# A change to a kernel

A Trainium2 kernel in Tile. Each change is traced through the code before it is run; then its result is given, and at the end why.

## The inputs

From the reference program:

~~~python
D_MODEL = 1024
BATCH = 1
SEQ = 256
DEPTH = 2
BLOCK_Q = 128
ROPE_THETA = 500000.0
ROPE_FRAC = 4
HA = 4
DA = 128
HB = 4
DB = 128
KV_LATENT = 256
HI = 8
DI = 64
TOPK_MAX = 256
HC = 4
DC = 64
DCV = 128
D_FF = 2816
CONV_W = 3
ALPHA = (2 * DEPTH) ** 0.25
BETA = (8 * DEPTH) ** -0.25
LN_EPS = 1e-5
RMS_EPS = 1e-6
IN_WIDTHS = (HA * DA, HA * DA, HA * DA, HA,
             HB * DB, KV_LATENT, HI * DI, DI, HI,
             HC * 2 * DC, HC * 2 * DC, HC * DCV)
D_IN = sum(IN_WIDTHS)
kernel_name = 'fox_dsa_diff_gated_hybrid'
_drawn_inputs = setup_inputs
def setup_inputs(seed: int = 0) -> dict:
    key = jax.random.key(seed)
    ks = jax.random.split(key, 26)
    f32 = jnp.float32
    def nrm(k, shape, fan_in, gain=1.0):
        return jax.random.normal(k, shape, f32) * (gain * fan_in ** -0.5)
    def gain_vec(k, shape):
        return 1.0 + 0.02 * jax.random.normal(k, shape, f32)
    def small(k, shape):
        return 0.02 * jax.random.normal(k, shape, f32)
    x = jax.random.normal(ks[0], (BATCH, SEQ, D_MODEL), f32)
    offs = jax.random.randint(ks[1], (BATCH, 1), 0, SEQ, dtype=jnp.int32)
    positions = offs + jnp.arange(SEQ, dtype=jnp.int32)[None, :]
    b_f = jnp.linspace(2.0, 6.0, HA, dtype=f32)[None, :] + 0.1 * jax.random.normal(ks[4], (DEPTH, HA), f32)
    return {
        'x': x,
        'positions': positions,
        'ln_in_g': gain_vec(ks[2], (D_MODEL,)),
        'ln_in_b': small(ks[3], (D_MODEL,)),
        'w_in': nrm(ks[5], (DEPTH, D_MODEL, D_IN), D_MODEL),
        'b_f': b_f,
        'kv_norm_g': gain_vec(ks[6], (DEPTH, KV_LATENT)),
        'w_ukv': nrm(ks[7], (DEPTH, KV_LATENT, 2 * DB), KV_LATENT),
        'lam_qk': 0.1 * jax.random.normal(ks[8], (DEPTH, 4, DC), f32),
        'diff_norm_g': gain_vec(ks[9], (DEPTH, DCV)),
        'w_gate': nrm(ks[10], (DEPTH, D_MODEL, 3 * D_MODEL), D_MODEL),
        'w_br_a': nrm(ks[11], (DEPTH, HA * DA, D_MODEL), HA * DA, BETA),
        'w_br_b': nrm(ks[12], (DEPTH, HB * DB, D_MODEL), HB * DB, BETA),
        'w_br_c': nrm(ks[13], (DEPTH, HC * DCV, D_MODEL), HC * DCV, BETA),
        'w_out': nrm(ks[14], (DEPTH, D_MODEL, D_MODEL), D_MODEL, BETA),
        'ln1_g': gain_vec(ks[15], (DEPTH, D_MODEL)),
        'ln1_b': small(ks[16], (DEPTH, D_MODEL)),
        'w_up': nrm(ks[17], (DEPTH, D_MODEL, 2 * D_FF), D_MODEL),
        'conv_w': nrm(ks[18], (DEPTH, CONV_W, D_FF), CONV_W),
        'conv_b': small(ks[19], (DEPTH, D_FF)),
        'w_down': nrm(ks[20], (DEPTH, D_FF, D_MODEL), D_FF, BETA),
        'ln2_g': gain_vec(ks[21], (DEPTH, D_MODEL)),
        'ln2_b': small(ks[22], (DEPTH, D_MODEL)),
    }
def setup_inputs(seed=0):
    import zlib
    import numpy as np
    out = dict(_drawn_inputs(seed))
    spreads = {}
    factors = {'kv_norm_g': 8.0, 'lam_qk': 8.0, 'diff_norm_g': 8.0, 'conv_b': 8.0}
    for name, (base, spread) in spreads.items():
        noise = np.random.default_rng([zlib.crc32(name.encode()), seed]).standard_normal(out[name].shape)
        drawn = base * np.exp(spread * noise) if base else spread * noise
        out[name] = __import__('jax').numpy.asarray(drawn.astype(out[name].dtype))
    for name, factor in factors.items():
        out[name] = (out[name] * factor).astype(out[name].dtype)
    return out
~~~

## The kernel

This version passes the check below. Parts that the changes do not touch are left out, as marked.

~~~python
import math
from contextlib import ExitStack
import numpy as np
import concourse.bass as bass
import concourse.tile as tile
from concourse import mybir
from concourse._compat import with_exitstack
F32 = mybir.dt.float32
R32 = mybir.dt.float32r
BF16 = mybir.dt.bfloat16
I32 = mybir.dt.int32
AF = mybir.ActivationFunctionType
ALU = mybir.AluOpType
AX = mybir.AxisListType
P = 128
D = 1024
KD = D // P
S = 256
DEPTH = 2
TOPK = 64
LATENT = 256
D_FF = 2816
NPAIR = D_FF // 256
NFT = D_FF // P
ALPHA = (2 * DEPTH) ** 0.25
LN_EPS = 1e-5
RMS_EPS = 1e-6
OFF = dict(aq=0, ak=512, av=1024, af=1536, bq=1540, bc=2052, biq=2308, bik=2820,
           biw=2884, cq=2892, ck=3404, cv=3916)
NG1 = 332
MASKED = -1.0e38
PICKED = -3.0e38
PICK_T = -2.0e38
C_ID, C_TRI, C_M01, C_INVF, C_COL, C_BM, C_W = 0, 128, 256, 512, 528, 534, 538
HL_BUFS = 16
RAW_BUFS = 4
# ... lines 37 to 39 left out
SM_BUFS = 28
# ... lines 41 to 59 left out
    def add(n, kts, cols=512, k0=0):
        step = 2 if cols <= 512 else 1
        for k in range(k0, k0 + kts, step):
            plan.append((n, k, step, cols))
# ... lines 64 to 86 left out
class Stream:
    def __init__(self, nc, ve, sc, clocks, flat, raw_pool, hl_pool, plan):
        self.nc, self.flat, self.raw_pool, self.hl_pool = nc, flat, raw_pool, hl_pool
        self.ve, self.sc, self.clocks = ve, sc, clocks
        self.hold = False
# ... lines 92 to 94 left out
        for (_, _, kts, cols) in plan:
            n = kts * cols
            c = len(self.chunks)
            self.chunks.append((off, n))
            off += P * n
# ... lines 100 to 104 left out
    def dma(self):
        if self.next_dma < len(self.chunks):
            c = self.next_dma
            off, n = self.chunks[c]
            t = self.raw_pool.tile([P, 1024], F32, name=f"raw{c}", tag="raw")
            src = bass.AP(tensor=self.flat.tensor, offset=off, ap=[[n, P], [1, n]])
            self.nc.sync.dma_start(t[:, :n], src)
            self.dma_clk = max(self.dma_clk, self.split_at.get(c - RAW_BUFS, 0)) + 1600
            self.clocks.done[t.name] = self.dma_clk + 2000
            self.raw[c] = t
            self.next_dma += 1
    def split(self, lo=None):
        i = self.next_split
        if i >= len(self.items):
            return
        c, q, w = self.items[i]
        t = self.hl_pool.tile([P, 2, 512], R32, name=f"hl{i}", tag="hl")
        r = self.raw[c][:, q:q + w]
        clk = self.clocks.clk
        clk["ACT"] = max(clk["ACT"], self.free_at.get(i - HL_BUFS, 0))
        self.sc.activation(t[:, 0, :w], r, AF.Copy)
        (lo or self.ve).tensor_tensor(t[:, 1, :w], r, t[:, 0, :w].bitcast(F32), ALU.subtract)
        self.hl[i] = t
        self.next_split += 1
        if i + 1 == len(self.items) or self.items[i + 1][0] != c:
            del self.raw[c]
            self.split_at[c] = clk["DVE"]
            self.dma()
    def take(self):
        t = self.hl[self.used]
        self.used += 1
        return t
    def free(self, n=1):
        for _ in range(n):
            del self.hl[self.freed]
            self.free_at[self.freed] = self.clocks.clk["PE"]
            self.freed += 1
        self.refill(2 * n)
    def refill(self, most, lo=None):
        while not self.hold and most > 0 and self.next_split < self.freed + HL_BUFS and self.next_split < len(self.items):
            self.split(lo)
            most -= 1
class Clocks:
    def __init__(self):
        self.clk = dict(PE=0.0, DVE=0.0, ACT=0.0, POOL=0.0)
        self.done = {}
# ... lines 151 to 166 left out
    def note(self, eng, op, args, kw):
        aps = [x for x in list(args) + list(kw.values()) if isinstance(x, bass.AP)]
        if not aps:
            return
        out = aps[0]
# ... lines 172 to 179 left out
    def now(self, eng):
        return max(self.clk[eng], self.clk["PE"])
class Engine:
    def __init__(self, real, key, clocks):
        self.real, self.key, self.clocks = real, key, clocks
    def __getattr__(self, op):
        f = getattr(self.real, op)
        def call(*args, **kw):
            f(*args, **kw)
            self.clocks.note(self.key, op, args, kw)
        return call
class Tasks:
    def __init__(self, clocks):
        self.live = []
        self.att = 0
        self.clocks = clocks
    def add(self, g):
        self.live.append(g)
    def tick(self, idle=0):
        self.clocks.clk["PE"] += idle
        for g in list(self.live):
            try:
                next(g)
            except StopIteration:
                self.live.remove(g)
    def until(self, cond):
        n = 0
        while not cond():
            self.tick(300)
            n += 1
            assert n < 2000
def par(*gens):
    gens = list(gens)
    while gens:
        for g in list(gens):
            try:
                next(g)
            except StopIteration:
                gens.remove(g)
        if gens:
            yield
@with_exitstack
def tile_hybrid(ctx: ExitStack, tc: tile.TileContext, a: dict, out: bass.AP):
    nc = tc.nc
    clocks = Clocks()
    ve, sc = Engine(nc.vector, "DVE", clocks), Engine(nc.scalar, "ACT", clocks)
    pe, gp = Engine(nc.tensor, "PE", clocks), Engine(nc.gpsimd, "POOL", clocks)
    cpool = ctx.enter_context(tc.tile_pool(name="cpool", bufs=1))
    rawp = ctx.enter_context(tc.tile_pool(name="rawp", bufs=RAW_BUFS))
    hlp = ctx.enter_context(tc.tile_pool(name="hlp", bufs=HL_BUFS))
    hp = ctx.enter_context(tc.tile_pool(name="hp", bufs=1))
    op = ctx.enter_context(tc.tile_pool(name="op", bufs=3))
    s4 = ctx.enter_context(tc.tile_pool(name="s4", bufs=S4_BUFS))
    s2 = ctx.enter_context(tc.tile_pool(name="s2", bufs=S2_BUFS))
    s1 = ctx.enter_context(tc.tile_pool(name="s1", bufs=S1_BUFS))
    ss = ctx.enter_context(tc.tile_pool(name="ss", bufs=SM_BUFS))
    accp = ctx.enter_context(tc.tile_pool(name="accp", bufs=4, space=bass.MemoryType.PSUM))
    attp = ctx.enter_context(tc.tile_pool(name="attp", bufs=4, space=bass.MemoryType.PSUM))
    ctx.enter_context(tc.manual_schedule())
    T = Tasks(clocks)
    plan, downs = stream_plan()
    W = Stream(nc, ve, sc, clocks, a["w"], rawp, hlp, plan * DEPTH)
    uid = [0]
    def nm(s):
        uid[0] += 1
        return f"{s}_{uid[0]}"
    def acc():
        return accp.tile([P, 512], F32, name=nm("acc"), tag="acc")
    def att():
        while T.att >= 4:
            yield
        T.att += 1
        return attp.tile([P, 512], F32, name=nm("att"), tag="att")
    def att_free():
        T.att -= 1
    def t4(shape, dt=F32, n="t4"):
        return s4.tile(shape, dt, name=nm(n), tag="s4")
    def t2(shape, dt=F32, n="t2"):
        return s2.tile(shape, dt, name=nm(n), tag="s2")
    def small(shape, n="sm"):
        return ss.tile(shape, F32, name=nm(n), tag="sm")
    def t1(shape, n, dt=F32):
        return s1.tile(shape, dt, name=nm(n), tag="s1")
    def bc_load(t, src, n, off=0):
        gp.dma_start(t, bass.AP(tensor=src.tensor, offset=off, ap=[[0, P], [1, n]]))
    def ready(eng, *aps, slack=0):
        while any(clocks.done.get(x.name, 0) > clocks.now(eng) + slack for x in aps):
            yield
    def mm(o, l, r, start, stop=True):
        pe.matmul(o, l, r, start=start, stop=stop, skip_group_check=True)
    def mm3(o, lh, ll, rh, rl, start, stop):
        mm(o, lh, rh, start, False)
        mm(o, ll, rh, False, False)
        mm(o, lh, rl, False, stop)
    h = [[hp.tile([P, 512], F32, name=f"h{t}{q}") for q in range(2)] for t in range(2)]
    cst = cpool.tile([P, C_W], F32, name="cst")
    posi = cpool.tile([P, 2], I32, name="posi")
    xv = a["x"].rearrange("o (t p) d -> p (o t) d", p=P)
    for t in range(2):
        for q in range(2):
            nc.sync.dma_start(h[t][q], xv[:, t, 512 * q:512 * q + 512])
    sc.dma_start(posi, a["positions"].rearrange("o (t p) -> p (o t)", p=P))
    sc.dma_start(cst, a["cst"])
    for _ in range(RAW_BUFS):
        W.dma()
    lng = hp.tile([P, D], F32, name="lng0", tag="lng")
    lnb = hp.tile([P, D], F32, name="lnb0", tag="lnb")
    bc_load(lng, a["ln_in_g"], D)
    bc_load(lnb, a["ln_in_b"], D)
    bf = cpool.tile([P, DEPTH, 4], F32, name="bf")
    kvg = cpool.tile([P, DEPTH, LATENT], F32, name="kvg")
    lamq = t2([P, DEPTH, 256], n="lamq")
    nlam = cpool.tile([P, DEPTH], F32, name="nlam")
    dg = cpool.tile([P, DEPTH, P], F32, name="dg")
    convp = cpool.tile([P, DEPTH, NFT, 4], F32, name="convp")
    bc_load(bf, a["b_f"], DEPTH * 4)
    bc_load(kvg, a["kv_norm_g"], DEPTH * LATENT)
    bc_load(lamq, a["lam_qk"], DEPTH * 256)
    bc_load(dg, a["diff_norm_g"], DEPTH * P)
    gp.dma_start(convp, a["convp"])
    ident = cst[:, C_ID:C_ID + P]
    tri = cst[:, C_TRI:C_TRI + P]
    negid = cpool.tile([P, P], BF16, name="negid")
    m01 = cpool.tile([P, 256], BF16, name="m01")
    m38 = cpool.tile([P, 256], F32, name="m38")
    ones = cpool.tile([P, P], F32, name="ones")
    half_pi = cpool.tile([P, 1], F32, name="half_pi")
    mhalf = cpool.tile([P, 8], F32, name="mhalf")
    ve.memset(ones, 1.0)
    ve.memset(half_pi, math.pi / 2)
    ve.memset(mhalf, -0.5)
    ve.tensor_scalar(negid, ident, MASKED, None, ALU.mult)
    ve.tensor_copy(m01, cst[:, C_M01:C_M01 + 256])
    ve.tensor_scalar(m38, cst[:, C_M01:C_M01 + 256], MASKED, None, ALU.mult)
    posf = cpool.tile([P, 2], F32, name="posf")
    ang = cpool.tile([P, 2, 16], F32, name="ang")
    rn = cpool.tile([P, 2, 16], F32, name="rn")
    cc16 = cpool.tile([P, 2, 32], F32, name="cc16")
    sn16 = cpool.tile([P, 2, 32], F32, name="sn16")
    cc8 = cpool.tile([P, 2, 16], F32, name="cc8")
    sn8 = cpool.tile([P, 2, 16], F32, name="sn8")
    rope_tab = {16: (cc8, sn8), 32: (cc16, sn16)}
    def rotary_tables():
        ve.tensor_copy(posf, posi)
        for t in range(2):
            ve.tensor_scalar(ang[:, t, :], cst[:, C_INVF:C_INVF + 16], posf[:, t:t + 1], None, ALU.mult)
        ve.tensor_scalar(rn, ang, 1.0 / (2 * math.pi), 12582912.0, ALU.mult, ALU.add)
        ve.tensor_scalar(rn, rn, 12582912.0, None, ALU.subtract)
        c1 = 6.28125
        c2 = float(np.float32(np.float32((2 * math.pi - c1) * 2 ** 20).astype(np.int64) / 2.0 ** 20))
        c3 = float(np.float32(2 * math.pi - c1 - c2))
        for c in (c1, c2, c3):
            ve.scalar_tensor_tensor(ang, rn, -c, ang, ALU.mult, ALU.add)
        ve.tensor_scalar(ang, ang, 3.1415925, -3.1415925, ALU.min, ALU.max)
        sc.activation(sn16[:, :, 16:32], ang, AF.Sin)
        ve.scalar_tensor_tensor(ang, ang, -1.0, ang, ALU.mult, ALU.min)
        sc.activation(cc16[:, :, 0:16], ang, AF.Sin, bias=half_pi)
        ve.tensor_scalar(sn16[:, :, 0:16], sn16[:, :, 16:32], -1.0, None, ALU.mult)
        ve.tensor_copy(cc16[:, :, 16:32], cc16[:, :, 0:16])
        for q in range(2):
            ve.tensor_copy(cc8[:, :, 8 * q:8 * q + 8], cc16[:, :, 0:16:2])
            ve.tensor_copy(sn8[:, :, 8 * q:8 * q + 8], sn16[:, :, 16 * q:16 * q + 16:2])
    def lambdas():
        for l in range(DEPTH):
            lam_init = 0.8 - 0.6 * math.exp(-0.3 * l)
            lpr = t1([P, 2, 64], "lpr")
            lsum = small([P, 2], "lsum")
            lq = lamq[:, l, :].rearrange("p (a b c) -> p a b c", a=2, b=2)
            ve.tensor_tensor(lpr, lq[:, :, 0, :], lq[:, :, 1, :], ALU.mult)
            ve.tensor_reduce(lsum, lpr, AX.X, ALU.add)
            sc.activation(lsum, lsum, AF.Exp)
            ve.scalar_tensor_tensor(nlam[:, l:l + 1], lsum[:, 1:2], lam_init, lsum[:, 0:1],
                                    ALU.subtract, ALU.subtract)
            ve.tensor_scalar(dg[:, l, :], dg[:, l, :], 1.0 - lam_init, None, ALU.mult)
    def new_hT():
        return (hp.tile([P, KD, S], R32, name=nm("hTh"), tag="hTh"),
                hp.tile([P, KD, S], R32, name=nm("hTl"), tag="hTl"))
    def ln_half(tb, q, st, bank=None):
        hs = h[tb][q]
        if bank is not None:
            ve.scalar_tensor_tensor(hs, hs, ALPHA, bank, ALU.mult, ALU.add)
        ve.bn_stats(st[:, q, :], hs)
    def ln_apply(tb, st, g, b):
        mv = small([P, 2], "mv")
        ve.bn_aggr(mv, st)
        ve.tensor_scalar(mv[:, 1:2], mv[:, 1:2], LN_EPS, None, ALU.add)
        rs = small([P, 1], "rs")
        gp.tensor_tensor(rs, mv[:, 1:2], mhalf[:, :1], ALU.pow)
        y = h[tb]
        for q in range(2):
            ve.scalar_tensor_tensor(y[q], y[q], mv[:, 0:1], g[:, 512 * q:512 * q + 512], ALU.subtract, ALU.mult)
        for q in range(2):
            ve.scalar_tensor_tensor(y[q], y[q], rs, b[:, 512 * q:512 * q + 512], ALU.mult, ALU.add)
    def transpose4(dst, src, n=4):
        for i in range(n):
            pe.transpose(dst[:, i * P:(i + 1) * P], src[:, i * P:(i + 1) * P], ident)
    def split_out(hi, lo, src):
        sc.activation(hi, src, AF.Copy)
        ve.tensor_tensor(lo, src, hi.bitcast(F32), ALU.subtract)
    def ln_tail(tb, st, hT, g, b, flag):
        ln_apply(tb, st, g, b)
        for q in range(2):
            yield from ready("PE", h[tb][q])
            bk = yield from att()
            transpose4(bk, h[tb][q])
            split_out(hT[0][:, 4 * q:4 * q + 4, tb * P:(tb + 1) * P],
                      hT[1][:, 4 * q:4 * q + 4, tb * P:(tb + 1) * P],
                      bk.rearrange("p (k t) -> p k t", k=4))
            att_free()
        flag.add(tb)
    def unit_x(lhs, kts, ncols):
        bk = [acc(), acc()]
        for k in range(kts):
            w = W.take()
            for tb in range(2):
                lh, ll = lhs(k, tb)
                mm3(bk[tb][:, :ncols], lh, ll, w[:, 0, :ncols], w[:, 1, :ncols], k == 0, k == kts - 1)
                T.tick()
            W.free()
        return bk
    def unit_x_tbfirst(lhs, kts, ncols, ready=None):
        bk = [acc(), acc()]
        ws = [W.take() for _ in range(kts)]
        for tb in range(2):
            if ready:
                T.until(lambda: tb in ready)
            for k in range(kts):
                lh, ll = lhs(k, tb)
                mm3(bk[tb][:, :ncols], lh, ll, ws[k][:, 0, :ncols], ws[k][:, 1, :ncols], k == 0, k == kts - 1)
                if tb == 1:
                    W.free()
                T.tick()
        return bk
    def unit_w(hT, bks):
        for k in range(KD):
            w = W.take()
            for i in range(4):
                o = bks[i // 2][:, (i % 2) * 256:(i % 2) * 256 + 256]
                l = w[:, :, i * P:(i + 1) * P]
                first = k == 0 and i % 2 == 0
                mm(o, l[:, 0, :], hT[0][:, k, :], first, False)
                mm(o, l[:, 1, :], hT[0][:, k, :], False, False)
                mm(o, l[:, 0, :], hT[1][:, k, :], False, k == KD - 1)
                if i % 2:
                    T.tick()
            W.free()
    def rope(s, H, rot):
        cc, sn = rope_tab[rot]
        hf = rot // 2
        x = s.rearrange("p t (h d) -> p t h d", h=H)
        u = t1([P, 2, H, rot], "ru")
        v = t1([P, 2, H, rot], "rv")
        def b(tab):
            return tab.unsqueeze(2).broadcast_to([P, 2, H, tab.shape[-1]])
        ve.tensor_tensor(u, x[:, :, :, 0:rot], b(cc), ALU.mult)
        ve.tensor_tensor(v[:, :, :, 0:hf], x[:, :, :, hf:rot], b(sn[:, :, 0:hf]), ALU.mult)
        ve.tensor_tensor(v[:, :, :, hf:rot], x[:, :, :, 0:hf], b(sn[:, :, hf:rot]), ALU.mult)
        ve.tensor_tensor(x[:, :, :, 0:rot], u, v, ALU.add)
    def layer(l, hT, hflag):
        F = {}
        wu = t2([P, 2, 256], n="wu")
        gp.dma_start(wu, a["w_ukv"][l])
        lhs = lambda k, tb: (hT[0][:, k, tb * P:(tb + 1) * P], hT[1][:, k, tb * P:(tb + 1) * P])
        def evac(bk, ncols=512):
            s = t4([P, 2, ncols])
            for tb in range(2):
                sc.activation(s[:, tb, :], bk[tb][:, :ncols], AF.Copy)
            return s
        def task_g1(g1):
            ssq = small([P, 2], "ssq")
            junk = t2([P, LATENT])
            for tb in range(2):
                sc.activation(junk, g1[:, tb, :LATENT], AF.Square, accum_out=ssq[:, tb:tb + 1])
            ve.tensor_scalar(ssq, ssq, 1.0 / LATENT, RMS_EPS, ALU.mult, ALU.add)
            rr = small([P, 2], "rr")
            gp.tensor_tensor(rr, ssq, mhalf[:, :2], ALU.pow)
            ki = g1[:, :, 256:320]
            rope(ki, 1, 16)
            kd = t2([P, 2, 2, 64])
            for q in range(2):
                ve.tensor_copy(kd[:, :, q, :], ki)
            biw = small([P, 2, 8], "biw")
            ve.tensor_scalar(biw, g1[:, :, 320:328], 8 ** -0.5, None, ALU.mult)
            F["biw"] = biw
            kvn = t2([P, 2, LATENT])
            for tb in range(2):
                ve.scalar_tensor_tensor(kvn[:, tb, :], g1[:, tb, :LATENT], rr[:, tb:tb + 1],
                                        kvg[:, l, :], ALU.mult, ALU.mult)
            z = small([P, 2, 4], "z")
            e = small([P, 2, 4], "e")
            u = small([P, 2, 4], "u")
            d = small([P, 2, 4], "d")
            lf = small([P, 2, 4], "lf")
            ve.tensor_tensor(z, g1[:, :, 328:332],
                             bf[:, l, :].unsqueeze(1).broadcast_to([P, 2, 4]), ALU.add)
            ve.scalar_tensor_tensor(e, z, -1.0, z, ALU.mult, ALU.min)
            sc.activation(e, e, AF.Exp)
            wul = t4([P, 2, 2, 256], R32)
            split_out(wul[:, 0], wul[:, 1], wu)
            yield from ready("DVE", e)
            ve.tensor_scalar(u, e, 1.0, None, ALU.add)
            ve.tensor_scalar(d, u, 1.0, None, ALU.subtract)
            ve.tensor_tensor(d, e, d, ALU.subtract)
            sc.activation(e, u, AF.Ln)
            ve.reciprocal(u, u)
            ve.tensor_tensor(d, d, u, ALU.mult)
            ve.tensor_tensor(e, e, d, ALU.add)
            ve.scalar_tensor_tensor(lf, z, 0.0, e, ALU.min, ALU.subtract)
            lf16 = small([P, 2, 16], "lf16")
            ve.tensor_copy(lf16.rearrange("p t (h j) -> p t h j", j=4),
                           lf.unsqueeze(3).broadcast_to([P, 2, 4, 4]))
            yield from ready("PE", kvn, kd, lf16)
            bk = yield from att()
            for k in range(2):
                for tb in range(2):
                    pe.transpose(bk[:, k * 256 + tb * P:k * 256 + tb * P + P], kvn[:, tb, k * P:(k + 1) * P], ident)
            bi = yield from att()
            for tb in range(2):
                pe.transpose(bi[:, tb * P:(tb + 1) * P], kd[:, tb].rearrange("p a b -> p (a b)"), ident)
            c16 = bi[0:16, 256:512]
            mm(c16[:, 0:P], lf16[:, 0, :], tri, False)
            mm(c16[:, P:256], lf16[:, 0, :], ones, False)
            mm(c16[:, P:256], lf16[:, 1, :], tri, False)
            yield from ready("ACT", bk, bi)
            kvT = t4([P, 2, 2, 256], R32)
# ... lines 505 to 515 left out
            augR = t4([16, 4, 256], R32, "augR")
            col = lambda i: cst[0:16, C_COL + i:C_COL + i + 1]
            ve.tensor_copy(chr_, c16)
            ve.tensor_copy(ch, chr_.bitcast(F32))
            ve.tensor_tensor(cl, c16, ch, ALU.subtract)
            att_free()
            ve.tensor_scalar(t_, ch, col(0), col(2), ALU.mult, ALU.add)
# ... lines 523 to 525 left out
            for q in range(4):
                ve.tensor_scalar(augR[:, q, :], ch, cst[0:16, C_BM + q:C_BM + q + 1], None, ALU.mult)
            F["aug"] = (augL, augR)
            yield from ready("PE", kvT, wul)
            bk = yield from att()
            for tb in range(2):
                for k in range(2):
                    ts = slice(tb * P, (tb + 1) * P)
                    mm3(bk[:, tb * 256:tb * 256 + 256], kvT[:, 0, k, ts], kvT[:, 1, k, ts],
                        wul[:, 0, k, :], wul[:, 1, k, :], tb == 0 and k == 0, True)
            yield from ready("ACT", bk)
            kv = t2([P, 2, 256])
# ... lines 538 to 540 left out
            vb = cpool.tile([P, 2, P], F32, name=nm("vb"), tag="vb")
# ... lines 542 to 545 left out
            for tb in range(2):
                pe.transpose(bk[:, tb * P:(tb + 1) * P], kv[:, tb, 0:P], ident)
            yield from ready("ACT", bk)
            kbT = cpool.tile([P, 256], F32, name=nm("kbT"), tag="kbT")
            sc.activation(kbT, bk[:, 0:256], AF.Copy)
            att_free()
            F["kbT"] = kbT
        def task_rope_T(s, H, rot, scale, key):
            yield from ready("DVE", s)
            rope(s, H, rot)
            yield from ready("PE", s)
            o = t4([P, 4, 256])
            def job(tb):
                bk = yield from att()
                transpose4(bk, s[:, tb, :])
                yield from ready("ACT", bk)
                sc.activation(o[:, :, tb * P:(tb + 1) * P], bk.rearrange("p (k t) -> p k t", k=4),
                              AF.Copy, scale=scale)
                att_free()
            yield from par(job(0), job(1))
            F[key] = o
        def need(*keys):
            while any(k not in F for k in keys):
                yield
            for k in keys:
                yield from ready("PE", *(F[k] if isinstance(F[k], tuple) else (F[k],)))
        def task_index():
# ... lines 573 to 578 left out
            def job(qb, hs):
                kw = P * (qb + 1)
                bk = yield from att()
                for n, i in enumerate(hs):
                    o = 64 * (i % 2)
                    mm(bk[:, n * kw:(n + 1) * kw], qiT[o:o + 64, i // 2, qb * P:(qb + 1) * P],
                       kiT[o:o + 64, 0:kw], n == 0)
                yield from ready("ACT", bk)
# ... lines 587 to 602 left out
            sb0 = cpool.tile([P, P], BF16, name=nm("sb0"), tag="sb0")
            sb1 = cpool.tile([P, 256], BF16, name=nm("sb1"), tag="sb1")
            ve.scalar_tensor_tensor(sb0, s0, PICK_T, m01[:, P:256], ALU.is_gt, ALU.add)
            ve.scalar_tensor_tensor(sb1, s1, PICK_T, m01, ALU.is_gt, ALU.add)
            F["sel"] = (sb0, sb1)
        def softmax4(emit, p0, p1, rinv, norm=True):
            def job(qb, ms):
                kw = P * (qb + 1)
# ... lines 611 to 629 left out
        def emit_causal(bk, qb, nmap):
            if qb == 0:
                mm(bk.rearrange("p (n k) -> p n k", n=4), negid,
                   m01[:, P:256].unsqueeze(1).broadcast_to([P, 4, P]), True)
            else:
                v = bk.rearrange("p (n k) -> p n k", n=2)
                mm(v[:, :, P:256], negid, m01[:, P:256].unsqueeze(1).broadcast_to([P, 2, P]), True)
        def transpose_p(p0, p1, q0, q1):
            def job(src, dst, eng):
                bk = yield from att()
                for m in range(4):
                    pe.transpose(bk[:, m * P:(m + 1) * P], src[:, m, :], ident)
                yield from ready("ACT" if eng == 0 else "DVE", bk)
                v = bk.rearrange("p (m t) -> p m t", m=4)
                if eng == 0:
                    sc.activation(dst, v, AF.Copy)
                else:
                    ve.tensor_copy(dst, v)
                att_free()
            yield from par(job(p0, q0[:, :, 0:P], 0), job(p1[:, :, 0:P], q0[:, :, P:256], 1),
                           job(p1[:, :, P:256], q1, 0))
        def pv(q0, q1, vals, key):
            oT = op.tile([P, 2, 4, 256], R32, name=nm("oT"), tag="oT")
            def job(m0):
                bk = yield from att()
                for n in range(2):
                    m = m0 + n
                    mm(bk[:, n * 256:n * 256 + 256], vals(0, m), q0[:, m, :], n == 0)
                    mm(bk[:, n * 256 + P:n * 256 + 256], vals(1, m), q1[:, m, :], False)
                yield from ready("ACT", bk)
                split_out(oT[:, 0, m0:m0 + 2, :], oT[:, 1, m0:m0 + 2, :],
                          bk.rearrange("p (n t) -> p n t", n=2))
                att_free()
            yield from par(job(0), job(2))
            F[key] = oT
        def task_B():
            yield from need("sel", "qbT", "kbT", "vb")
            qbT, kbT, vb, sel = F["qbT"], F["kbT"], F["vb"], F["sel"]
            def emit(bk, qb, ms):
                kw = P * (qb + 1)
                mm(bk.rearrange("p (n k) -> p n k", n=len(ms)), negid,
                   sel[qb].unsqueeze(1).broadcast_to([P, len(ms), kw]), True)
                for n, m in enumerate(ms):
                    mm(bk[:, n * kw:(n + 1) * kw], qbT[:, m, qb * P:(qb + 1) * P], kbT[:, 0:kw], False)
            yield from attend(emit, lambda kb, m: vb[:, kb, :], "oB")
        def attend(emit, vals, key):
            p0 = t2([P, 4, P], n="p0")
            p1 = t4([P, 4, 256], n="p1")
            rinv = small([P, 2, 4], "rinv")
            yield from softmax4(emit, p0, p1, rinv)
            yield from ready("PE", p0, p1)
            q0 = t4([P, 4, 256], n="q0")
            q1 = t2([P, 4, P], n="q1")
            yield from transpose_p(p0, p1, q0, q1)
            yield from ready("PE", q0, q1)
            yield from pv(q0, q1, vals, key)
        def task_A():
            yield from need("qaT", "kaT", "av", "aug")
            qaT, kaT, av = F["qaT"], F["kaT"], F["av"]
            augL, augR = F["aug"]
            def emit(bk, qb, ms):
                kw = P * (qb + 1)
                emit_causal(bk, qb, len(ms))
                mm(bk.rearrange("p (n k) -> p n k", n=len(ms)), augL[:, qb * P:(qb + 1) * P],
                   augR[:, ms[0]:ms[0] + len(ms), 0:kw], False)
                for n, m in enumerate(ms):
                    mm(bk[:, n * kw:(n + 1) * kw], qaT[:, m, qb * P:(qb + 1) * P], kaT[:, m, 0:kw], False)
            yield from attend(emit, lambda kb, m: av[:, kb, m * P:(m + 1) * P], "oA")
        def task_C():
            yield from need("qcT", "kcT", "cv")
# ... lines 700 to 702 left out
            for c in range(2):
                def emit(bk, qb, ms):
                    kw = P * (qb + 1)
                    emit_causal(bk, qb, len(ms))
                    for n, m in enumerate(ms):
                        mm(bk[:, n * kw:(n + 1) * kw],
                           qcT[64 * c:64 * c + 64, m, qb * P:(qb + 1) * P],
                           kcT[64 * c:64 * c + 64, m, 0:kw], False)
                p0 = a0 if c == 0 else t2([P, 4, P], n="p0")
                p1 = a1 if c == 0 else t4([P, 4, 256], n="p1")
                rinv = small([P, 2, 4], "rinv")
                yield from softmax4(emit, p0, p1, rinv, norm=c == 0)
            ve.tensor_scalar(rinv, rinv, nlam[:, l:l + 1], None, ALU.mult)
            for qb, (pp, aa) in enumerate(((p0, a0), (p1, a1))):
                for m in range(4):
# ... lines 718 to 724 left out
            oc = t4([P, 2, 512], n="oc")
            ssq = small([P, 2, 4], "css")
            rr = small([P, 2, 4], "crr")
            def job(qb):
                bk = yield from att()
                for m in range(4):
                    o = bk[:, m * P:(m + 1) * P]
                    mm(o, q0[:, m, qb * P:(qb + 1) * P], cv[:, 0, m * P:(m + 1) * P], m == 0)
                    if qb:
                        mm(o, q1[:, m, :], cv[:, 1, m * P:(m + 1) * P], False)
                yield from ready("ACT", bk)
                for m in range(4):
                    sc.activation(oc[:, qb, m * P:(m + 1) * P], bk[:, m * P:(m + 1) * P], AF.Square,
                                  accum_out=ssq[:, qb, m:m + 1])
                ve.tensor_scalar(ssq[:, qb, :], ssq[:, qb, :], 1.0 / P, RMS_EPS, ALU.mult, ALU.add)
                gp.tensor_tensor(rr[:, qb, :], ssq[:, qb, :], mhalf[:, :4], ALU.pow)
                yield from ready("DVE", rr)
                for m in range(4):
                    ve.scalar_tensor_tensor(oc[:, qb, m * P:(m + 1) * P], bk[:, m * P:(m + 1) * P],
                                            rr[:, qb, m:m + 1], dg[:, l, :], ALU.mult, ALU.mult)
                att_free()
            yield from par(job(0), job(1))
            yield from ready("PE", oc)
            oT = op.tile([P, 2, 4, 256], R32, name=nm("oT"), tag="oT")
            def job2(qb):
                bk = yield from att()
                transpose4(bk, oc[:, qb, :])
                yield from ready("ACT", bk)
                split_out(oT[:, 0, :, qb * P:(qb + 1) * P], oT[:, 1, :, qb * P:(qb + 1) * P],
                          bk.rearrange("p (n t) -> p n t", n=4))
                att_free()
            yield from par(job2(0), job2(1))
            F["oC"] = oT
        sc.preload_act_table_set("natural_log_exp_and_others")
        bk = unit_x_tbfirst(lhs, KD, 512, hflag)
        T.add(task_rope_T(evac(bk), 4, 32, 128 ** -0.5, "qbT"))
        bk = unit_x(lhs, KD, NG1)
# ... lines 762 to 771 left out
        F["cv"] = evac(unit_x(lhs, KD, 512))
        for key, scale in (("qaT", 128 ** -0.5), ("kaT", 1.0)):
            bks = [acc(), acc()]
            unit_w(hT, bks)
            t = t4([P, 4, 256])
            for i in range(2):
                sc.activation(t[:, 2 * i:2 * i + 2, :], bks[i].rearrange("p (n t) -> p n t", n=2),
                              AF.Copy, scale=scale)
            F[key] = t
        T.add(task_A())
        F["av"] = evac(unit_x(lhs, KD, 512))
        lng = hp.tile([P, D], F32, name=nm("lng"), tag="lng")
        lnb = hp.tile([P, D], F32, name=nm("lnb"), tag="lnb")
        bc_load(lng, a["ln1_g"], D, l * D)
        bc_load(lnb, a["ln1_b"], D, l * D)
        mrg = [None, None]
        def gate():
            bk = unit_x(lhs, KD, 512)
            g = t4([P, 2, 512], n="gs")
            for tb in range(2):
                sc.activation(g[:, tb, :], bk[tb], AF.Sigmoid)
            return g
        def branch(key):
            T.until(lambda: key in F)
            oT = F[key]
            return unit_x(lambda k, tb: (oT[:, 0, k, tb * P:(tb + 1) * P], oT[:, 1, k, tb * P:(tb + 1) * P]),
                          4, 512)
        for key in ("oB", "oA"):
            for nh in range(2):
# ... lines 801 to 806 left out
                else:
                    for tb in range(2):
                        ve.tensor_tensor(g[:, tb, :], g[:, tb, :], bk[tb], ALU.mult)
                    gp.tensor_tensor(mrg[nh], mrg[nh], g, ALU.add)
        gc = [gate(), gate()]
        mT = [None, None]
        def task_merge(nh, bk):
            m = mrg[nh]
            mT[nh] = op.tile([P, 2, 4, 256], R32, name=nm("mT"), tag="oT")
# ... lines 816 to 818 left out
            for tb in range(2):
                yield from ready("PE", m)
                b2 = yield from att()
                transpose4(b2, m[:, tb, :])
                yield from ready("ACT", b2)
                split_out(mT[nh][:, 0, :, tb * P:(tb + 1) * P], mT[nh][:, 1, :, tb * P:(tb + 1) * P],
                          b2.rearrange("p (n t) -> p n t", n=4))
                att_free()
            F[f"mT{nh}"] = 1
        for nh in range(2):
            bk = branch("oC")
            T.add(task_merge(nh, bk))
        ob = [[acc(), acc()], [acc(), acc()]]
        T.until(lambda: "mT0" in F)
        for nh in range(2):
            for k in range(4):
                w = W.take()
                for tb in range(2):
                    ts = slice(tb * P, (tb + 1) * P)
                    mm3(ob[nh][tb], mT[0][:, 0, k, ts], mT[0][:, 1, k, ts], w[:, 0, :], w[:, 1, :], k == 0, False)
                    T.tick()
                W.free()
        T.until(lambda: "mT1" in F)
        ws = [[W.take() for k in range(4)] for nh in range(2)]
        hT1, flag1 = new_hT(), set()
        for tb in range(2):
            ts = slice(tb * P, (tb + 1) * P)
            st = small([P, 2, 6], "bst")
            for nh in range(2):
                for k in range(4):
                    w = ws[nh][k]
                    mm3(ob[nh][tb], mT[1][:, 0, k, ts], mT[1][:, 1, k, ts], w[:, 0, :], w[:, 1, :], False, k == 3)
                    if tb:
                        W.free()
                    T.tick()
                ln_half(tb, nh, st, ob[nh][tb])
            T.add(ln_tail(tb, st, hT1, lng, lnb, flag1))
        acts = {}
        def get_att():
            g = att()
            while True:
                try:
                    next(g)
                except StopIteration as e:
                    return e.value
                T.tick()
        ws = [W.take() for _ in range(KD)]
        us = []
        for tb in range(2):
            T.until(lambda: tb in flag1)
            bk = acc()
            for k in range(KD):
                ts = slice(tb * P, (tb + 1) * P)
                mm3(bk, hT1[0][:, k, ts], hT1[1][:, k, ts], ws[k][:, 0, :], ws[k][:, 1, :], k == 0, k == KD - 1)
                if tb:
                    W.free()
                T.tick()
            u = t2([P, 512], n="up0")
            sc.activation(u, bk, AF.Copy)
            us.append(u)
        lng = hp.tile([P, D], F32, name=nm("lng"), tag="lng")
        lnb = hp.tile([P, D], F32, name=nm("lnb"), tag="lnb")
        bc_load(lng, a["ln2_g"], D, l * D)
        bc_load(lnb, a["ln2_b"], D, l * D)
        def task_act(j, G, V):
            yield from ready("ACT", G)
            c = t2([P, 2, 256], n="cv")
            cw = lambda f, i: convp[:, l, 2 * j + f, i:i + 1]
            for f in range(2):
                g = G[:, f * 256:f * 256 + 256]
                sc.activation(c[:, f, :], g, AF.Identity, bias=cw(f, 3), scale=cw(f, 2))
            for f in range(2):
                g = G[:, f * 256:f * 256 + 256]
# ... lines 892 to 900 left out
            sc.activation(t[:, 0], c, AF.Copy)
            ve.tensor_tensor(t[:, 1], c, t[:, 0].bitcast(F32), ALU.subtract)
            acts[j] = t
        def task_first():
            G = yield from att()
            V = yield from att()
            for tb in range(2):
                yield from ready("PE", us[tb])
                for i in range(4):
                    o = (G if i < 2 else V)[:, (i % 2) * 256 + tb * P:(i % 2) * 256 + tb * P + P]
                    pe.transpose(o, us[tb][:, i * P:(i + 1) * P], ident)
            yield from task_act(0, G, V)
        dacc = None
        for j in range(NPAIR):
            if j == 0:
                T.add(task_first())
                continue
            G, V = get_att(), get_att()
            unit_w(hT1, [G, V])
            T.add(task_act(j, G, V))
            if j in downs and downs[j] and dacc is None:
                dacc = [[acc(), acc()], [acc(), acc()]]
            last = j == NPAIR - 1
            for d in downs.get(j, []):
                if last and d >= NPAIR - 2:
                    continue
                T.until(lambda: d in acts)
                for f in range(2):
                    for nh in range(2):
                        w = W.take()
                        for tb in range(2):
                            ts = slice(tb * P, (tb + 1) * P)
                            mm3(dacc[nh][tb], acts[d][:, 0, f, ts], acts[d][:, 1, f, ts], w[:, 0, :], w[:, 1, :],
                                d == 0 and f == 0, False)
                            T.tick()
                        W.free()
        ws = {(d, f, nh): W.take() for d in (NPAIR - 2, NPAIR - 1) for f in range(2) for nh in range(2)}
        hT2, flag2 = new_hT(), set()
        for tb in range(2):
            ts = slice(tb * P, (tb + 1) * P)
            st = small([P, 2, 6], "bst")
            for nh in range(2):
                for d in (NPAIR - 2, NPAIR - 1):
                    T.until(lambda: d in acts)
                    for f in range(2):
                        w = ws[d, f, nh]
                        mm3(dacc[nh][tb], acts[d][:, 0, f, ts], acts[d][:, 1, f, ts], w[:, 0, :], w[:, 1, :],
                            False, d == NPAIR - 1 and f == 1)
                        if tb:
                            W.free()
                        T.tick()
                ln_half(tb, nh, st, dacc[nh][tb])
            if l < DEPTH - 1:
                T.add(ln_tail(tb, st, hT2, lng, lnb, flag2))
            else:
                ln_apply(tb, st, lng, lnb)
                for q in range(2):
                    (nc.sync, sc)[q].dma_start(out[0, tb * P:(tb + 1) * P, 512 * q:512 * q + 512],
                                               h[tb][q])
        return hT2, flag2
    hT, hflag = new_hT(), set()
    for tb in range(2):
        st = small([P, 2, 6], "bst")
        for q in range(2):
            ln_half(tb, q, st)
        T.add(ln_tail(tb, st, hT, lng, lnb, hflag))
        T.tick()
        W.refill(4, gp)
    T.until(lambda: len(hflag) == 2)
    W.refill(HL_BUFS)
    rotary_tables()
    lambdas()
    for l in range(DEPTH):
        hT, hflag = layer(l, hT, hflag)
        while T.live:
            if l < DEPTH - 1 and len(hflag) < 2:
                break
            T.tick()
def lay_out(inp):
    plan, _ = stream_plan()
    parts = []
    for l in range(DEPTH):
        w_in = inp["w_in"][l]
        mats = {n: w_in[:, OFF[n]:OFF[n] + 512] for n in ("biq", "bq", "cq", "ck", "cv", "aq", "ak", "av")}
        mats["g1"] = np.concatenate([w_in[:, OFF["bc"]:OFF["bc"] + 256], w_in[:, OFF["bik"]:OFF["bik"] + 64],
                                     w_in[:, OFF["biw"]:OFF["biw"] + 8], w_in[:, OFF["af"]:OFF["af"] + 4]], axis=1)
        for nh in range(2):
            for b, n in enumerate(("w_br_a", "w_br_b", "w_br_c")):
                mats[f"gate{b}{nh}"] = inp["w_gate"][l][:, b * D + nh * 512:b * D + nh * 512 + 512]
                mats[f"br{b}{nh}"] = inp[n][l][:, nh * 512:nh * 512 + 512]
            mats[f"out{nh}"] = inp["w_out"][l][:, nh * 512:nh * 512 + 512]
        for j in range(NPAIR):
            mats[f"up{j}"] = np.concatenate([inp["w_up"][l][:, 256 * j:256 * j + 256],
                                             inp["w_up"][l][:, D_FF + 256 * j:D_FF + 256 * j + 256]], axis=1)
# ... lines 995 to 999 left out
def kernel(**inputs):
# ... lines 1001 to 1004 left out
    arrays = {n: np.ascontiguousarray(inp[n]) for n in
              ("x", "positions", "ln_in_g", "ln_in_b", "b_f", "kv_norm_g", "lam_qk", "diff_norm_g",
               "ln1_g", "ln1_b", "ln2_g", "ln2_b")}
    arrays["w"] = lay_out(inp)
    arrays["w_ukv"] = np.ascontiguousarray(
        inp["w_ukv"].reshape(DEPTH, 2, P, 256).transpose(0, 2, 1, 3))
    conv = np.concatenate([inp["conv_w"], inp["conv_b"][:, None, :]], axis=1)
    arrays["convp"] = np.ascontiguousarray(conv.reshape(DEPTH, 4, NFT, P).transpose(3, 0, 2, 1))
    arrays["cst"] = const_array()
    nc = _bacc.Bacc("TRN2", target_bir_lowering=False, num_devices=1)
    aps = {n: nc.dram_tensor(f"in_{n}_dram", v.shape, mybir.dt.from_np(v.dtype), kind="ExternalInput").ap()
           for n, v in arrays.items()}
    out = nc.dram_tensor("out_0_dram", (1, S, D), F32, kind="ExternalOutput").ap()
# ... lines 1018 to 1022 left out
~~~

## The check

Each version is built for the chip and then run in the instruction-level simulator with its race detector on. The run must end, and the outputs must be finite and agree with the reference within bounds. A version can fail by a data race, a semaphore race, a deadlock, NaN or inf, wrong values, a read of memory that it has not written, or a refusal by the build. The simulator fills memory that was never written with NaN and refuses most reads of bytes that still belong to an earlier tile. Tile gives a tile its slot at its first write; tiles of one tag take their slots in the order in which the code first writes them, while other ready work may be reordered; a deadlock over slots is found when the kernel is built.

## Change 1, to the kernel above

~~~diff
--- before.py
+++ after.py
@@ -277,9 +277,9 @@
     xv = a["x"].rearrange("o (t p) d -> p (o t) d", p=P)
     for t in range(2):
         for q in range(2):
-            nc.sync.dma_start(h[t][q], xv[:, t, 512 * q:512 * q + 512])
+            (nc.sync, sc)[q].dma_start(h[t][q], xv[:, t, 512 * q:512 * q + 512])
+    sc.dma_start(cst, a["cst"])
     sc.dma_start(posi, a["positions"].rearrange("o (t p) -> p (o t)", p=P))
-    sc.dma_start(cst, a["cst"])
     for _ in range(RAW_BUFS):
         W.dma()
     lng = hp.tile([P, D], F32, name="lng0", tag="lng")
@@ -292,11 +292,12 @@
     nlam = cpool.tile([P, DEPTH], F32, name="nlam")
     dg = cpool.tile([P, DEPTH, P], F32, name="dg")
     convp = cpool.tile([P, DEPTH, NFT, 4], F32, name="convp")
-    bc_load(bf, a["b_f"], DEPTH * 4)
-    bc_load(kvg, a["kv_norm_g"], DEPTH * LATENT)
-    bc_load(lamq, a["lam_qk"], DEPTH * 256)
-    bc_load(dg, a["diff_norm_g"], DEPTH * P)
-    gp.dma_start(convp, a["convp"])
+    def small_loads():
+        bc_load(bf, a["b_f"], DEPTH * 4)
+        bc_load(kvg, a["kv_norm_g"], DEPTH * LATENT)
+        bc_load(lamq, a["lam_qk"], DEPTH * 256)
+        bc_load(dg, a["diff_norm_g"], DEPTH * P)
+        gp.dma_start(convp, a["convp"])
     ident = cst[:, C_ID:C_ID + P]
     tri = cst[:, C_TRI:C_TRI + P]
     negid = cpool.tile([P, P], BF16, name="negid")
@@ -308,9 +309,15 @@
     ve.memset(ones, 1.0)
     ve.memset(half_pi, math.pi / 2)
     ve.memset(mhalf, -0.5)
-    ve.tensor_scalar(negid, ident, MASKED, None, ALU.mult)
-    ve.tensor_copy(m01, cst[:, C_M01:C_M01 + 256])
-    ve.tensor_scalar(m38, cst[:, C_M01:C_M01 + 256], MASKED, None, ALU.mult)
+    wz = cpool.tile([P, 256], BF16, name="wz")
+    ve.memset(wz, 0.0)
+    wb = accp.tile([P, 512], F32, name="wb", tag="acc")
+    for i in range(24):
+        mm(wb[:, 0:256], wz[:, 0:P], wz, True)
+    def masks():
+        ve.tensor_scalar(negid, ident, MASKED, None, ALU.mult)
+        ve.tensor_copy(m01, cst[:, C_M01:C_M01 + 256])
+        ve.tensor_scalar(m38, cst[:, C_M01:C_M01 + 256], MASKED, None, ALU.mult)
     posf = cpool.tile([P, 2], F32, name="posf")
     ang = cpool.tile([P, 2, 16], F32, name="ang")
     rn = cpool.tile([P, 2, 16], F32, name="rn")
@@ -359,17 +366,25 @@
         if bank is not None:
             ve.scalar_tensor_tensor(hs, hs, ALPHA, bank, ALU.mult, ALU.add)
         ve.bn_stats(st[:, q, :], hs)
-    def ln_apply(tb, st, g, b):
+    def ln_apply(tb, st, g, b, on_dve=True):
         mv = small([P, 2], "mv")
         ve.bn_aggr(mv, st)
         ve.tensor_scalar(mv[:, 1:2], mv[:, 1:2], LN_EPS, None, ALU.add)
         rs = small([P, 1], "rs")
         gp.tensor_tensor(rs, mv[:, 1:2], mhalf[:, :1], ALU.pow)
-        y = h[tb]
+        if on_dve:
+            for q in range(2):
+                y, gq, bq = h[tb][q], g[:, 512 * q:512 * q + 512], b[:, 512 * q:512 * q + 512]
+                ve.scalar_tensor_tensor(y, y, mv[:, 0:1], gq, ALU.subtract, ALU.mult)
+                ve.scalar_tensor_tensor(y, y, rs, bq, ALU.mult, ALU.add)
+            return
+        nmr = small([P, 1], "nmr")
+        ve.scalar_tensor_tensor(nmr, mv[:, 0:1], -1.0, rs, ALU.mult, ALU.mult)
         for q in range(2):
-            ve.scalar_tensor_tensor(y[q], y[q], mv[:, 0:1], g[:, 512 * q:512 * q + 512], ALU.subtract, ALU.mult)
-        for q in range(2):
-            ve.scalar_tensor_tensor(y[q], y[q], rs, b[:, 512 * q:512 * q + 512], ALU.mult, ALU.add)
+            y, gq, bq = h[tb][q], g[:, 512 * q:512 * q + 512], b[:, 512 * q:512 * q + 512]
+            sc.activation(y, y, AF.Identity, bias=nmr, scale=rs)
+            gp.tensor_tensor(y, y, gq, ALU.mult)
+            gp.tensor_tensor(y, y, bq, ALU.add)
     def transpose4(dst, src, n=4):
         for i in range(n):
             pe.transpose(dst[:, i * P:(i + 1) * P], src[:, i * P:(i + 1) * P], ident)
@@ -401,7 +416,7 @@
         bk = [acc(), acc()]
         ws = [W.take() for _ in range(kts)]
         for tb in range(2):
-            if ready:
+            if ready is not None:
                 T.until(lambda: tb in ready)
             for k in range(kts):
                 lh, ll = lhs(k, tb)
@@ -840,6 +855,7 @@
                 W.free()
         T.until(lambda: "mT1" in F)
         ws = [[W.take() for k in range(4)] for nh in range(2)]
+        W.hold = True
         hT1, flag1 = new_hT(), set()
         for tb in range(2):
             ts = slice(tb * P, (tb + 1) * P)
@@ -853,6 +869,8 @@
                     T.tick()
                 ln_half(tb, nh, st, ob[nh][tb])
             T.add(ln_tail(tb, st, hT1, lng, lnb, flag1))
+        T.tick()
+        W.hold = False
         acts = {}
         def get_att():
             g = att()
@@ -935,6 +953,7 @@
                             T.tick()
                         W.free()
         ws = {(d, f, nh): W.take() for d in (NPAIR - 2, NPAIR - 1) for f in range(2) for nh in range(2)}
+        W.hold = True
         hT2, flag2 = new_hT(), set()
         for tb in range(2):
             ts = slice(tb * P, (tb + 1) * P)
@@ -953,10 +972,12 @@
             if l < DEPTH - 1:
                 T.add(ln_tail(tb, st, hT2, lng, lnb, flag2))
             else:
-                ln_apply(tb, st, lng, lnb)
+                ln_apply(tb, st, lng, lnb, tb == 1)
                 for q in range(2):
                     (nc.sync, sc)[q].dma_start(out[0, tb * P:(tb + 1) * P, 512 * q:512 * q + 512],
                                                h[tb][q])
+        T.tick()
+        W.hold = False
         return hT2, flag2
     hT, hflag = new_hT(), set()
     for tb in range(2):
@@ -965,9 +986,9 @@
             ln_half(tb, q, st)
         T.add(ln_tail(tb, st, hT, lng, lnb, hflag))
         T.tick()
-        W.refill(4, gp)
-    T.until(lambda: len(hflag) == 2)
-    W.refill(HL_BUFS)
+    W.refill(HL_BUFS, gp)
+    small_loads()
+    masks()
     rotary_tables()
     lambdas()
     for l in range(DEPTH):
~~~

### Trace

1. The hunks, in order.
- a. `h[t][1]` loads move to the ACT queue; `cst` is loaded before `posi`.
- b. Loads of `bf`, `kvg`, `lamq` (tag s2), `dg`, `convp` are wrapped in `small_loads()`.
- c. New `wz` [128,256] BF16, new PSUM tile `wb` (tag acc), 24 matmuls; writes of `negid`, `m01`, `m38` are wrapped in `masks()`.
- d. `ln_apply` loop merged; new ACT/POOL path with `nmr` (tag sm).
- e. `if ready is not None`.
- f. `W.hold` around the end of the out projection, plus one `T.tick()`.
- g. `W.hold` around the down tail, plus one tick; last layer calls `ln_apply(..., tb == 1)`.
- h. Prologue: `W.refill(4, gp)` and `T.until(len(hflag) == 2)` removed; `W.refill(HL_BUFS, gp)`, `small_loads()`, `masks()` added.

2. Hunks a, b and the masks. Is anything read before its moved write? In h the order is `small_loads()`, `masks()`, `rotary_tables()`, `lambdas()`, then `layer`. `lambdas` reads `lamq` and `dg`; `task_g1` reads `bf` and `kvg`; `task_act` reads `convp`; the mask readers are in the attention tasks. `ln_tail`, added before these, reads besides `h`, `st` and what it writes itself only `ident` (from `cst`), `mhalf`, `lng`, `lnb`, all written above it. Every writer precedes its reader in trace order, and Tile supplies the semaphores. The ACT loads are plain copies without a cast, legal on HWDGE.

3. Warm-up. `wz` is written by `ve.memset(wz, 0.0)` before the read. Stationary `wz[:, 0:P]` is 128×128, moving is 128×256, both bf16. The output is 256 fp32 columns, 1 KiB, inside one bank. Each matmul has start set and writes zeros. `wb` takes acc slot 1 of 4 and has no reader, so it releases after matmul 24. The first unit takes two more slots; the next takes the fourth and then `wb`'s. `accp` remains 4 banks, and SBUF grows by 512 B per partition. All of this sits ahead of the first transpose on PE and waits only on the memset.

4. Hunk d. The DVE path still does subtract-mult then mult-add on each half. The new path gives y·rs + nmr with nmr = −mean·rs, then ×g, then +b, which is the same LayerNorm. `bias` and `scale` are [128,1] fp32 SBUF operands. The POOL operands `h`, `lng`, `lnb` are all SBUF, so the PSUM ban is not touched. Consecutive POOL ops use the same partitions for input and output. The store of `h[0][q]` is traced after these writes.

5. Hunks e and h. `hflag` may now be empty on entry, and the old truthiness test would have skipped the wait. With `is not None`, `T.until(lambda: tb in ready)` ticks until `flag.add(tb)`, after both `split_out` calls for that tb. The `hT` columns of tb are therefore written before `lhs(k, tb)` reads them. `refill(16)` makes splits 0..15 while `next_split < 0 + 16`; POOL reads raw and `hl`, both SBUF. Splits need only DMAs, and raw slots free as chunks finish. The take of 8 items at layer 0 is covered.

6. Stream accounting. `take` is `t = self.hl[self.used]`, a trace-time lookup that needs `used < next_split`. Let F be `freed`. `free()` adds 1 to F, then `refill(2)` splits up to two, capped at F+16. In steady state `next_split` = F+16. Under hold, `refill` does nothing, and no line refills when hold is cleared; `T.tick()` only advances tasks, none of which calls `W` in the printed lines.

7. Hunk f, counted. Let F0 be F at the `ws` take of 2×4 = 8 items: used = F0+8, next_split = F0+16. The 8 frees at tb = 1 add no splits, so F = F0+8 and next_split = F0+16. Next is `ws = [W.take() for _ in range(KD)]`, items F0+8..F0+15. Does the last exist? F0+15 < F0+16, so it does, with no margin. The 8 frees that follow each split two: next_split runs F0+18, F0+20, up to F0+32, against caps F0+25, F0+26, up to F0+32. The window is full again before `unit_w` at j = 1. Was it full at F0? After the deficit of step 8, unit by unit frees restore it within 8 frees, long before.

8. Hunk g, counted. The take is 2×2×2 = 8 items, with 8 frees under hold, the same figures. For l = 0 the next consumer is `unit_x_tbfirst(lhs, KD, 512, hflag)` taking 8 items, exactly those already split, and its frees restore 16. For l = 1 the 8 taken items are the end of the plan and `next_split` already equals `len(items)`. The item construction in `__init__` and `stream_plan` is left out. Each split is still traced after the free of the item 16 earlier; deferring splits only moves them later.

9. The extra ticks: can they cross the att slots or engine queues? `att()` counts `T.att` to at most 4, and `att_free()` follows the traced readers, so a fifth tile is only created after a release is traceable. The tick after `T.add(ln_tail(1, ...))` traces `ln_apply` for tb 1 earlier than before. It reads `st` after both `ln_half` calls, and `lng`/`lnb` of the right generation.

10. Reload of `lng`/`lnb` (bufs 1). Could a reload be traced before a pending `ln_tail` reads the old tile? The ln1 load comes many units after `T.until(tb in ready)` for tb 1; the ln2 load comes after `T.until(lambda: tb in flag1)` for tb 1. Both tails have run by then. New `hTh`/`hTl` tiles are written only after the old readers, as the unchanged lines arrange.

11. Ring tags. `nmr` adds one sm tile in the final LayerNorm, where only `st`, `mv`, `rs` are live, against 28 slots. `lamq` is now first written later but read at once by `lambdas()`, before `wu` needs s2. In the prologue, four sm tiles for `mv`/`rs` plus two `st` and two `lsum` stay under 28. The timing model in `note` and the values of S2_BUFS and S4_BUFS are left out; changed clocks may shift task interleaving and so the number of live scratch tiles.

12. Prologue queues. DVE ops in `lambdas` wait on `lamq`, issued on POOL after the splits, whose inputs come from ACT and SP DMAs. ACT's `Exp` waits on that DVE work, and later `split_out` waits behind it. Every wait points to an earlier traced instruction, so no cycle forms.

13. Weighing. No fault follows from the printed lines. The residual risks are a slot shortage from shifted interleaving, a builder objection to the unread `wb`, and the zero-margin take. The riskiest new access is the 8-item `W.take()` right after `W.hold = False`; it is closed by the cap `self.next_split < self.freed + HL_BUFS` having left 16 split items before the hold. The version is expected to pass.

Verdict before the run: it passes the check (chance of passing: 72 in 100).

### Result

The version passed the check.

## Why change 1 passed

A near version read memory that it had not written, or went out of bounds:

~~~text
RuntimeError: Attempt to read data for sbuf tensor hTh_2_163 (id: 38) accessed memory that's uninitialized
~~~

From that version to this one:

~~~diff
--- before.py
+++ after.py
@@ -417,5 +417,5 @@
         ws = [W.take() for _ in range(kts)]
         for tb in range(2):
-            if ready:
+            if ready is not None:
                 T.until(lambda: tb in ready)
             for k in range(kts):
~~~

The weakest place is the first `unit_x_tbfirst(lhs, KD, 512, hflag)` of layer 0. The change removes `T.until(lambda: len(hflag) == 2)`, which made the old `if ready:` safe on that call by filling the set first. Each `ln_tail` now gets only the prologue's ticks, and it yields in `ready("PE", h[tb][q])` until the modelled clocks catch up, so `hflag` can be empty on entry. An empty set is false in Python. The test is made per tb, so at tb = 0 the near version skips `T.until(lambda: tb in ready)` and traces `mm3` on `lhs(k, 0)`, which reads `hT[0][:, k, 0:128]`, before `split_out` has written it. Tile orders a read only behind writes traced earlier, so that read has no writer to wait on.

The near version's message names `hTh_2_163` as uninitialized; that is the `hTh` tag from `new_hT`, and the number 2 makes it the prologue's tile, since only `lamq` calls `nm` before it. With `if ready is not None`, the wait runs even when the set passed is empty, and `flag.add(tb)` follows both `split_out` calls for that tb.

The rule comes from the code and the message. On a chip the near version would likely read stale SBUF (not run).

The trace in hindsight. The forecast was right. Step 5 decided it, naming the empty `hflag` and `is not None`. Step 13 ranked the zero-margin take above that read; the near run points to the `hTh` read. Steps 7 and 3 count F0+8 to F0+15 taken, F0+32 reached after 8 frees, 512 B for `wz`. Steps 7 and 8 rested on the left-out `stream_plan` and `__init__`; step 11 on the left-out `note`, S2_BUFS and S4_BUFS. The pass settles, for the build and simulator, the slot shortage, the unread `wb` and the zero-margin take.

To carry over. When a change removes a trace-time wait that filled a readiness set, check every later test of that set for the empty case, since `if ready:` then skips the wait and the read is traced before its writer.
